# Trunk layer: mLSTM mixing, memory attention, squared-ReLU feed-forward and RMS norm

A Trainium2 kernel in Tile, and a series of changes to it. Each change is traced through the code, then its result is given.

The kernel handles the 1024 tokens in two halves of 512, mixing them with an mLSTM and with attention over 256 memory rows, and then applies a feed-forward block with squared ReLU and a final RMS norm. Operands are split into a high and a low F32R part, and `mm3` adds three matmuls into one of eight PSUM banks. The feed-forward block works on 16 pairs of row blocks with seven products each; the activated blocks formed from these products and differences of those blocks sit in the seven slots of `o.h`, go to the DRAM tile `hd`, and are read back by `right_parts`. Weights pass through rotating `raw` and `w` slots, with high parts made on the scalar engine and low parts on the vector or GPSIMD engine. Reads and writes of each tile are tracked, and the waits between engines and DMAs follow from that tracking.

## The inputs

The reference program's inputs, by name, type and shape:

~~~text
x: float32 [1, 1024, 1024]
mem: float32 [1, 256, 1024]
positions: int32 [1, 1024]
mem_norm: float32 [1024]
w_mem_kv: float32 [1024, 512]
norm_mix0: float32 [1024]
w_in0: float32 [1024, 2568]
b_igate0: float32 [4]
b_fgate0: float32 [4]
w_conv0: float32 [4, 768]
w_hnorm0: float32 [4, 192]
w_out0: float32 [1024, 1024]
norm_ffn0: float32 [1024]
w_ff1_0: float32 [1024, 4096]
w_ff2_0: float32 [4096, 1024]
norm_mix1: float32 [1024]
w_in1: float32 [1024, 928]
w_qnorm1: float32 [384]
w_uq1: float32 [384, 1152]
w_kvnorm1: float32 [256]
w_ukv1: float32 [256, 1536]
w_out1: float32 [1024, 1024]
norm_ffn1: float32 [1024]
w_ff1_1: float32 [1024, 4096]
w_ff2_1: float32 [4096, 1024]
final_norm: float32 [1024]
~~~

## The kernel

This version passes the check below. Parts that the changes do not touch are left out, as marked.

~~~python
from contextlib import ExitStack
import concourse.bass as bass
import concourse.tile as tile
from concourse import mybir
from concourse.masks import make_identity
from concourse._compat import with_exitstack
F32 = mybir.dt.float32
F32R = mybir.dt.float32r
AF = mybir.ActivationFunctionType
ALU = mybir.AluOpType
AX = mybir.AxisListType
P = 128
D = 1024
KB = D // P
S = 1024
HT = 512
TPH = HT // P
NMEM = 256
H = 4
DK = 96
DV = 192
VA = DV + 2
VCOL = 2 * DV + 4
DFF = 4096
NPAIR = DFF // (2 * P)
NCH = NPAIR // 2
EPS = 1e-6
SQK = 0.25 * DK ** -0.5
SMEM = 64 ** -0.5
@with_exitstack
def trunk_kernel(ctx, tc, a, out):
    nc = tc.nc
    V, A, G, T = nc.vector, nc.scalar, nc.gpsimd, nc.tensor
    const = ctx.enter_context(tc.tile_pool(name="const", bufs=1))
    wpool = ctx.enter_context(tc.tile_pool(name="w", bufs=1))
    qkx = ctx.enter_context(tc.tile_pool(name="qkx", bufs=2))
    cm = ctx.enter_context(tc.tile_pool(name="cm", bufs=2))
    psum = ctx.enter_context(tc.tile_pool(name="ps", bufs=8, space=bass.MemoryType.PSUM))
    dram = ctx.enter_context(tc.tile_pool(name="dr", bufs=2, space=bass.MemoryType.DRAM))
    def ps(name):
        return psum.tile([P, 512], F32, tag="ps", name=name)
    small = const.tile([P, 4 * KB + 32], F32, name="small")
    nc.scalar.dma_start(small[:, :4 * KB + 24], a["cols"])
    ones = const.tile([P, P], F32, name="ones")
    V.memset(ones, 1.0)
    spare = const.tile([P, 1], F32, name="spare")
# ... lines 47 to 50 left out
    ident = const.tile([P, P], F32, name="ident")
    make_identity(nc, ident)
    tri = const.tile([P, P], F32, name="tri")
    G.affine_select(tri, ones, pattern=[[1, P]], compare_op=ALU.is_ge, fill=0.0,
                    base=0, channel_multiplier=-1)
    last = cm.tile([P, P], F32, name="last", bufs=1)
    G.affine_select(last, ones, pattern=[[0, P]], compare_op=ALU.is_ge, fill=0.0,
                    base=-(P - 1), channel_multiplier=1)
    ones_r = cm.tile([P, P], F32R, name="ones_r", bufs=1)
    V.tensor_copy(ones_r, ones)
    mhalf = const.tile([P, 16], F32, name="mhalf")
    V.memset(mhalf, -0.5)
    g_mix, g_mem, g_ffn, g_fin = (small[:, i * KB:(i + 1) * KB] for i in range(4))
    taps = small[:, 4 * KB:4 * KB + 24].rearrange("p (b j) -> p b j", j=4)
    gbias = const.tile([P, 2 * H], F32, name="gbias")
    xa = const.tile([P, 2, KB, HT], F32R, name="xa")
    def load_w(src, n, name, pool=None, engine=G):
        raw = wpool.tile([P, 512], F32, tag="raw", name=f"r_{name}", bufs=4)
        nc.sync.dma_start(raw[:, :n], src)
        if pool:
            w = pool.tile([P, 2, 2, 512], F32R, tag="hb", name=f"w_{name}", bufs=10)
            w = w[:, :, 0]
        else:
            w = wpool.tile([P, 2, 512], F32R, tag="w", name=f"w_{name}", bufs=5)
        A.activation(w[:, 0, :n], raw[:, :n], AF.Copy)
        i = engine.tensor_tensor(w[:, 1, :n], raw[:, :n], w[:, 0, :n], ALU.subtract)
        if engine is V:
            tc.keep_in_program_order(i)
        return w
    def mm3(out, lh, ll, rh, rl, start, stop, goes_on=False):
        T.matmul(out, lhsT=lh, rhs=rh, start=start, stop=False, skip_group_check=goes_on)
        T.matmul(out, lhsT=lh, rhs=rl, start=False, stop=False, skip_group_check=goes_on)
        T.matmul(out, lhsT=ll, rhs=rh, start=False, stop=stop, skip_group_check=goes_on)
    def split(hi, lo, src):
        A.activation(hi, src, AF.Copy)
        V.tensor_tensor(lo, src, hi, ALU.subtract)
    def split_scaled(hi, lo, src, col):
        A.activation(hi, src, AF.Copy, scale=col)
        V.scalar_tensor_tensor(lo, src, col, hi, ALU.mult, ALU.subtract)
    def add_square(acc, src, first, nm):
        n = src.shape[-1]
        if first:
            A.activation(acc[:, :n], src, AF.Square)
        else:
            sq = cm.tile([P, HT], F32, tag="tmp", name=f"sq_{nm}")
            A.activation(sq[:, :n], src, AF.Square)
            V.tensor_tensor(acc[:, :n], acc[:, :n], sq[:, :n], ALU.add)
    def rms(acc, n, nm, parts=None):
        nb = n // 32
        p = ps(f"ssq_{nm}")
        if parts:
            split(*parts, acc[:, :n])
            for i in range(2):
                T.matmul(p[:, :n], lhsT=ones_r, rhs=parts[i], start=i == 0, stop=i == 1)
        else:
            T.matmul(p[:, :n], lhsT=ones, rhs=acc[:, :n], start=True, stop=True)
        t = cm.tile([P, HT], F32, tag="tmp", name=f"rt_{nm}")
        V.transpose(t[:, :n], p[:, :n])
        c = cm.tile([P, 2, 16], F32, tag="rms_c", name=f"rc_{nm}")
        tv = t[:, :n].rearrange("p (b i) -> p b i", i=32)
        V.tensor_scalar(c[:, 0, :nb], tv[:, :, 0], 1.0 / D, EPS, ALU.mult, ALU.add)
        G.tensor_tensor(c[:, 1, :nb], c[:, 0, :nb], mhalf[:, :nb], ALU.pow)
        r = cm.tile([P, HT], F32, tag="rms_r", name=f"rr_{nm}")
        V.transpose(r[:, :n], c[:, 1, :nb].unsqueeze(2).broadcast_to([P, nb, 32]))
        return r, c[:, 1, :]
    def fast_rms(sums, n, nm):
        nb = n // 32
        p = ps(f"ssq_{nm}")
        for i, (o, s) in enumerate(sums):
            st["sum_end"] = T.matmul(p[:, :n], lhsT=o, rhs=s, start=i == 0, stop=i == len(sums) - 1).ins
        t = cm.tile([P, HT], F32, tag="tmp", name=f"rt_{nm}")
        V.transpose(t[:, :n], p[:, :n])
        c = cm.tile([P, 88], F32, tag="rms_o", name=f"rc_{nm}")[:, :48].rearrange("p (i b) -> p i b", i=3)
# ... lines 124 to 130 left out
        r = cm.tile([P, HT], F32, tag="rms_r", name=f"rr_{nm}")
        V.transpose(r[:, :n], y.unsqueeze(2).broadcast_to([P, nb, 32]))
        return r
    def rms_cols(c, n, nm):
        nt = n // P
        r = cm.tile([P, TPH], F32, tag="rms_k", name=f"rk_{nm}")
        cv = c[:, :4 * nt].rearrange("p (t q) -> p t q", q=4)
        for q in range(4):
            V.tensor_copy(r[32 * q:32 * q + 32, :nt], cv[32 * q:32 * q + 32, :, q])
        return r
    x1d = dram.tile([2, P, KB, HT], F32, tag="x1d", name="x1d", bufs=1)
    hd = dram.tile([NPAIR, P, 7, HT], F32, tag="hd", name="hd", bufs=1)
    later = []
    def wait(n):
        for _ in range(n):
            yield
    def run(dense, side=(), every=1, finish=True):
        side = iter(side)
        for i, _ in enumerate(dense):
            if i % every == every - 1:
                next(side, None)
            if later:
                later.pop(0)()
        if finish:
            for _ in side:
                pass
    def seq(*gens):
        for g in gens:
            yield from g
    att = ExitStack()
    mem = att.enter_context(tc.tile_pool(name="mem", bufs=1))
    at = att.enter_context(tc.tile_pool(name="at", bufs=1))
    kbd = mem.tile([P, 2, 2, 2 * NMEM], F32R, name="kbd")
    vmem = mem.tile([P, 2, 2, 2, 3, 64], F32R, name="vmem")
    halo = at.tile([P, 6, 3], F32, name="halo")
    whn = at.tile([P, H * DV], F32, name="whn")
    st = {}
    def load_x(h, k):
        raw = wpool.tile([P, HT], F32, tag="xr", name=f"x{h}{k}", bufs=2)
        nc.sync.dma_start(raw, a["xT"][h, :, k])
        if h == 0 and k < 2:
            col = g_mix[:, k:k + 1]
            V.tensor_scalar(xa[:, 0, k], raw, col, None, ALU.mult)
            V.scalar_tensor_tensor(xa[:, 1, k], raw, col, xa[:, 0, k], ALU.mult, ALU.subtract)
        else:
            split_scaled(xa[:, 0, k], xa[:, 1, k], raw, g_mix[:, k:k + 1])
        return raw
    def conv(h, b, qk):
        d = b + b // 3
        raw = qk[:, d]
        acc = at.tile([P, HT], F32, tag="cacc", name=f"ca{h}{b}", bufs=2)
# ... lines 182 to 190 left out
        th = cm.tile([P, HT], F32, tag="tmp", name=f"ct{h}{b}")
# ... lines 192 to 195 left out
    def project_qk(h):
        qk = qkx.tile([P, 8, HT], F32, tag="qk", name=f"qk{h}")
        st["qk", h] = qk
        acc = cm.tile([P, HT], F32, tag="acc", name=f"acc{h}")
# ... lines 200 to 224 left out
    def project_v(h):
        gi = at.tile([P, H, TPH], F32, tag="gi", name=f"gi{h}")
        gf = at.tile([P, H, TPH], F32, tag="gf", name=f"gf{h}")
        vs = []
        for t in range(TPH):
            v = at.tile([P, H, VA], F32, tag="v", name=f"v{h}{t}", bufs=4)
# ... lines 231 to 251 left out
    def project_o(h, nxt=None):
        gs = [at.tile([P, H, DV], F32, tag="g", name=f"g{h}{t}", bufs=4) for t in range(TPH)]
        st["g", h] = gs
        after = []
        hr = at.tile([P, TPH], F32, tag="hr", name=f"hr{h}", bufs=2)
# ... lines 257 to 279 left out
    def project_qmem(h):
        qm = mem.tile([P, 2, 2, HT], F32R, tag="qm", name=f"qm{h}")
        st["qm", h] = qm
        for b in range(2):
            p = ps(f"qm{h}{b}")
            for u in range(2):
                w = load_w(a["w_qm"][b, u], 512, f"qm{h}{b}{u}")
                for kk in range(4):
                    k = 4 * u + kk
                    c = slice(kk * P, (kk + 1) * P)
                    mm3(p, w[:, 0, c], w[:, 1, c], xa[:, 0, k], xa[:, 1, k], k == 0, k == KB - 1)
                if u == 0:
                    yield
            t = at.tile([P, HT], F32, tag="cacc", name=f"qmt{h}{b}", bufs=2)
            V.tensor_tensor(t, p, st["rbc", h], ALU.mult)
            split(qm[:, b, 0], qm[:, b, 1], t)
            yield
    def memory_load():
        xm = qkx.tile([P, KB, 2, NMEM], F32R, tag="qk", name="xm")
        acc = cm.tile([P, HT], F32, tag="acc", name="accm")
        for k in range(KB):
            raw = wpool.tile([P, HT], F32, tag="xr", name=f"xm{k}", bufs=2)
            nc.sync.dma_start(raw[:, :NMEM], a["memT"][:, k])
            split_scaled(xm[:, k, 0], xm[:, k, 1], raw[:, :NMEM], g_mem[:, k:k + 1])
            add_square(acc, raw[:, :NMEM], k == 0, f"m{k}")
            yield
        st["xm"] = xm, acc
    def memory_kv():
        xm, acc = st["xm"]
        zero = at.tile([P, HT], F32, tag="cacc", name="zero", bufs=2)
        V.memset(zero, 0.0)
        pk = []
        for b in range(2):
            p = ps(f"mk{b}")
            pk.append(p)
            for u in range(2):
                w = load_w(a["w_mk"][b, u], 512, f"mk{b}{u}")
                for kk in range(4):
                    k = 4 * u + kk
                    cc = slice(kk * P, (kk + 1) * P)
                    mm3(p[:, :NMEM], w[:, 0, cc], w[:, 1, cc], xm[:, k, 0], xm[:, k, 1], k == 0, k == KB - 1)
                if (b, u) == (1, 0):
                    rbc, c = rms(acc, NMEM, "m", [kbd[:, 1, i, :NMEM] for i in range(2)])
                    rk = rms_cols(c, NMEM, "m")
                yield
        for b, p in enumerate(pk):
            t = at.tile([P, HT], F32, tag="cacc", name=f"mkt{b}", bufs=2)
            V.tensor_tensor(t[:, :NMEM], p[:, :NMEM], rbc[:, :NMEM], ALU.mult)
            for e in range(2):
                rows = slice(64 * e, 64 * e + 64)
                own = slice(NMEM * e, NMEM * e + NMEM)
                oth = slice(NMEM * (1 - e), NMEM * (1 - e) + NMEM)
                A.activation(kbd[rows, b, :, oth], zero[rows].rearrange("p (i m) -> p i m", i=2), AF.Copy)
                A.activation(kbd[rows, b, 0, own], t[rows, :NMEM], AF.Copy)
                V.tensor_tensor(kbd[rows, b, 1, own], t[rows, :NMEM], kbd[rows, b, 0, own], ALU.subtract)
        for t in range(2):
            for j in range(2):
                A.activation(vmem[:, t, j, :, 1], zero[:, :2 * 64].rearrange("p (b d) -> p b d", b=2), AF.Copy)
        pv = [ps(f"mv{t}") for t in range(2)]
        for u in range(4):
            w = load_w(a["w_mv"][u], 512, f"mv{u}")
            for kk in range(2):
                k = 2 * u + kk
                cc = slice(kk * NMEM, (kk + 1) * NMEM)
                for t in range(2):
                    c = slice(t * P, (t + 1) * P)
                    mm3(pv[t][:, :NMEM], xm[:, k, 0, c], xm[:, k, 1, c], w[:, 0, cc], w[:, 1, cc],
                        k == 0, k == KB - 1)
            if u < 3:
                yield
        for t in range(2):
            s = at.tile([P, HT], F32, tag="cacc", name=f"mvt{t}", bufs=2)
            V.tensor_scalar(s[:, :NMEM], pv[t][:, :NMEM], rk[:, t:t + 1], None, ALU.mult)
            s = s[:, :NMEM].rearrange("p (b e d) -> p b e d", b=2, e=2)
            for b in range(2):
                split(vmem[:, t, 0, b, 0::2], vmem[:, t, 1, b, 0::2], s[:, b])
        yield
    def gates(h):
        n = H * TPH
        fl = lambda t: t.rearrange("p h c -> p (h c)")
        nt = lambda nm, bufs=1: at.tile([P, n], F32, tag=nm, name=f"{nm}{h}", bufs=bufs)
        f, ii = fl(st["gf", h]), fl(st["gi", h])
        e, u, l, a_c = nt("ge"), nt("gu"), nt("gl"), nt("ga", 2)
        bp, end = (at.tile([P, 2 * n], F32, tag=nm, name=f"{nm}{h}") for nm in ("gbp", "gend"))
# ... lines 364 to 370 left out
        V.scalar_tensor_tensor(l, f, 0.0, l, ALU.min, ALU.subtract)
        yield from wait(3)
        p = ps(f"gb{h}")
        T.matmul(p[:, 0:n], lhsT=tri, rhs=l, start=True, stop=True)
        V.tensor_copy(b_s, p[:, 0:n])
        V.tensor_tensor(a_c, ii, b_s, ALU.subtract)
        yield from wait(2)
        pt = ps(f"ga{h}")
        T.transpose(pt[:n, :P], in_=a_c, identity=ident)
        aT = cm.tile([P, HT], F32, tag="tmp", name=f"gaT{h}")[:n, :2 * P].rearrange("p (i j) -> p i j", i=2)
        V.tensor_copy(aT[:, 0], pt[:n, :P])
        V.tensor_tensor_scan(aT[:, 1], aT[:, 0], aT[:, 0], -3.0e38, ALU.max, ALU.max)
        pd = dram.tile([n, P], F32, tag="pd", name=f"pd{h}")
# ... lines 384 to 391 left out
        mp = at.tile([P, H, TPH + 1], F32, tag="mprev", name=f"mp{h}", bufs=2)
# ... lines 393 to 413 left out
    def mlstm_chunk(h, t):
# ... lines 415 to 418 left out
        m = at.tile([P, H, P], F32, tag="m", name=f"m{nm}", bufs=2)
# ... lines 420 to 422 left out
        w = at.tile([P, H, P], F32, tag="wt", name=f"wt{nm}", bufs=2)
# ... lines 424 to 437 left out
        if c < 2 * TPH - 1:
# ... lines 439 to 441 left out
            uk = at.tile([P, H, DK], F32, tag="uk", name=f"uk{nm}", bufs=2)
# ... lines 443 to 445 left out
        C = st.get("C")
# ... lines 447 to 452 left out
        if c < 2 * TPH - 1:
            pc = [ps(f"c{nm}{j}") for j in range(2)]
            C2 = at.tile([DK, H, VA], F32, tag="C", name=f"C{nm}", bufs=2)
# ... lines 456 to 465 left out
        y, g = at.tile([P, H * DV], F32, tag="y", name=f"y{nm}", bufs=4), st["g", h][t]
        st["y", h, t] = y
        sc = at.tile([P, 5, H], F32, tag="sc", name=f"sc{nm}", bufs=2)
# ... lines 469 to 485 left out
    def scores(h, t):
        c, tok, qm = h * TPH + t, slice(t * P, (t + 1) * P), st["qm", h]
        cst = at.tile([P, 3, H], F32, tag="cst", name=f"cst{c}", bufs=2)
        nmax, sm, rs = (cst[:, i] for i in range(3))
        prs = []
        for b in range(2):
            own = slice(2 * b, 2 * b + 2)
            p = ps(f"cs{c}{b}")
            mm3(p, qm[:, b, 0, tok], qm[:, b, 1, tok], kbd[:, b, 0], kbd[:, b, 1], True, True)
            pv = p.rearrange("p (e m) -> p e m", e=2)
            V.tensor_reduce(nmax[:, own], pv, AX.X, ALU.max)
            V.tensor_scalar(nmax[:, own], nmax[:, own], -SMEM, None, ALU.mult)
            pr = at.tile([P, 2, NMEM], F32, tag="pr", name=f"pr{c}{b}", bufs=2)
            for e in range(2):
                i = 2 * b + e
                A.activation(pr[:, e], pv[:, e], AF.Exp, bias=nmax[:, i:i + 1], scale=SMEM,
                             accum_out=sm[:, i:i + 1])
            V.reciprocal(rs[:, own], sm[:, own])
            for e in range(2):
                V.tensor_scalar(pr[:, e], pr[:, e], rs[:, 2 * b + e:2 * b + e + 1], None, ALU.mult)
            prs.append(pr)
        return prs
    def transposes(h, t, prs, pT):
        for b in range(2):
            pt = ps(f"ct{h * TPH + t}{b}")
            for e in range(2):
                for mb in range(2):
                    j = 2 * e + mb
                    T.transpose(pt[:, j * P:(j + 1) * P], in_=prs[b][:, e, mb * P:(mb + 1) * P], identity=ident)
            tok = slice(t % 2 * P, t % 2 * P + P)
            split(pT[:, 4 * b:4 * b + 4, 0, tok], pT[:, 4 * b:4 * b + 4, 1, tok],
                  pt.rearrange("p (j t) -> p j t", t=P))
    def values(h, t, pT):
        po = ps(f"co{h * TPH + t}")
        for b in range(2):
            o = po[:, b * 2 * P:(b + 1) * 2 * P]
            for e in range(2):
                for mb in range(2):
                    v = [vmem[:, mb, i, b].rearrange("p a d -> p (a d)")[:, 64 * e:64 * e + P] for i in range(2)]
                    j = 4 * b + 2 * e + mb
                    mm3(o, v[0], v[1], pT[:, j, 0], pT[:, j, 1], j % 4 == 0, j % 4 == 3)
        tok = slice((t - 1) * P, (t + 1) * P)
        V.tensor_copy(st["ym", h][:, :, tok], po.rearrange("p (b t) -> p b t", b=2))
    def tiles(h):
        st["ym", h] = at.tile([P, 2, HT], F32, tag="ym", name=f"ym{h}", bufs=2)
        pT = qkx.tile([P, 2 * H, 2, 2 * P], F32R, tag="qk", name=f"pT{h}")
        prs = scores(h, 0)
        yield from wait(3 - h)
        for t in range(TPH):
            transposes(h, t, prs, pT)
            if t < TPH - 1:
                prs = scores(h, t + 1)
            yield from wait(2)
            if t % 2:
                yield from wait(1)
                values(h, t, pT)
    def transpose_y(h, k):
        if k < 6:
            p = ps(f"yt{h}{k}")
            for t in range(TPH):
                T.transpose(p[:, t * P:(t + 1) * P], in_=st["y", h, t][:, k * P:(k + 1) * P], identity=ident)
        else:
            p = st["ym", h][:, k - 6]
        split(xa[:, 0, k], xa[:, 1, k], p)
    def project_out(h, nxt=None):
        acc = cm.tile([P, HT], F32, tag="acc", name=f"facc{h}")
        st["facc", h] = acc
        for b in range(KB):
            res = wpool.tile([P, HT], F32, tag="xr", name=f"res{h}{b}", bufs=2)
            nc.sync.dma_start(res, a["xT"][h, :, b])
            p = ps(f"wo{h}{b}")
            for u in range(2):
                w = load_w(a["w_out"][b, u], 512, f"wo{h}{b}{u}")
                for kk in range(4):
                    k = 4 * u + kk
                    c = slice(kk * P, (kk + 1) * P)
                    mm3(p, w[:, 0, c], w[:, 1, c], xa[:, 0, k], xa[:, 1, k], k == 0, k == KB - 1)
                if b == KB - 1 and nxt:
                    for k in range(4 * u, 4 * u + 4):
                        nxt(k)
                if u == 0:
                    yield
            if b == 0:
                x1 = st["x1", h] = qkx.tile([P, KB, HT], F32, tag="qk", name=f"x1{h}")
            V.tensor_tensor(x1[:, b], p, res, ALU.add)
            if h and b == KB - 1:
                sq = st["last_sq"] = cm.tile([P, HT], F32, tag="tmp", name="sq_last")
                st["squared"] = A.activation(sq, x1[:, b], AF.Square).ins
            else:
                add_square(acc, x1[:, b], b == 0, f"f{h}{b}")
            if b % 2:
                nc.sync.dma_start(x1d[h, :, b - 1:b + 1], x1[:, b - 1:b + 1])
            yield
    chunks = lambda h: seq(*(mlstm_chunk(h, t) for t in range(TPH)))
    run(project_qk(0))
    nc.sync.dma_start(gbias, a["gbias"].partition_broadcast(P))
    nc.sync.dma_start(whn, a["whn"].partition_broadcast(P))
    run(project_v(0), memory_load())
    run(seq(memory_kv(), project_qmem(0)), seq(wait(4), gates(0)))
    run(project_o(0), tiles(0))
    run(seq(project_qk(1), project_v(1)), chunks(0), every=2)
    rest = seq(gates(1), tiles(1), chunks(1))
    run(seq(project_qmem(1), project_o(1, lambda k: transpose_y(0, k))), rest, finish=False)
    run(project_out(0, lambda k: transpose_y(1, k)), rest)
    att.close()
    fp = ctx.enter_context(tc.tile_pool(name="ff", bufs=1))
    def right_tile(nm):
        return fp.tile([P, 2, 2, HT], F32R, tag="hb", name=nm, bufs=10)
    B11, B21, B22, T1, T2 = ([right_tile(f"{nm}_{k}") for k in range(2)] for nm in ("B11", "B21", "B22", "T1", "T2"))
    T3, T4 = ([xa[:, :, k:k + 2] for k in (b, b + 2)] for b in (0, 4))
    gain = lambda b: g_ffn[:, b:b + 1]
    ORDER = ("1", "2", "6", "5", "7", "4", "3")
    def w_parts(pool, srcs, nm, homes=None, on=None):
        raw = {}
        def load(key):
            tag, bufs = ("xr", 2) if key == "22" else ("raw", 4)
            r = wpool.tile([P, 512], F32, tag=tag, name=f"r_{nm}{key}", bufs=bufs)
            nc.sync.dma_start(r, srcs[key])
            raw[key] = r
        for key in srcs:
            if not homes:
                load(key)
            elif key in homes:
                raw[key] = homes[key]
                nc.sync.dma_start(raw[key], srcs[key])
        sums, made = {}, {}
        def comb(key, x, y, op):
            t = pool.tile([P, 512], F32, tag="sum", name=f"{key}_{nm}", bufs=3)
            i = (on or G).tensor_tensor(t, x, y, op)
            if on:
                tc.keep_in_program_order(i)
            sums[key] = t
            return t
        def add_up():
            comb("S1", raw["21"], raw["22"], ALU.add)
            comb("S2", sums["S1"], raw["11"], ALU.subtract)
        if homes:
            add_up()
            comb("S3", raw["11"], raw["21"], ALU.subtract)
        def get(i):
            if i not in made:
                made[i] = make(i, on or lows)
            return made[i]
        lows = None
        def again(*keys):
            nonlocal lows
            lows = V
            for key in keys:
                load(key)
        get.again = again
        def make(i, lows):
# ... lines 637 to 640 left out
            elif i == "6":
                if "S2" not in sums:
                    add_up()
                src = sums["S2"]
            elif i == "5":
                src = sums["S1"]
            elif i == "7":
                src = sums.get("S3") or comb("S3", raw["11"], raw["21"], ALU.subtract)
            elif i == "4":
                src = raw["22"]
            else:
                src = comb("S4", raw["12"], sums["S2"], ALU.subtract)
            w = wpool.tile([P, 2, 512], F32R, tag="w", name=f"w{i}_{nm}", bufs=5)
            A.activation(w[:, 0], src, AF.Copy)
            engine = lows or (V if i in "36" else G)
            low = engine.tensor_tensor(w[:, 1], src, w[:, 0], ALU.subtract)
            if lows:
                tc.keep_in_program_order(low)
            return w
        return get
    def pair_parts(p, homes=None, on=None):
        return w_parts(fp, {f"{i + 1}{j + 1}": a["w_ff1"][2 * p + i, j] for i in range(2) for j in range(2)},
                       f"a{p}", homes, on)
    x0, dense = st["x1", 0], project_out(1)
    hraw = [fp.tile([P, 2, HT], F32, tag="hraw", name=f"hs_{i}", bufs=2) for i in range(2)]
    for i, _ in enumerate(dense):
        if i == 4:
            r = rms(st["facc", 0], HT, "f0", [T2[0][:, i, 0] for i in range(2)])[0]
            tc.keep_in_program_order(A.preload_act_table_set("natural_log_exp_and_others"))
        if i >= 6 and i < 14:
            b = i - 6
            V.scalar_tensor_tensor(x0[:, b], x0[:, b], gain(b), r, ALU.mult, ALU.mult)
            t = (B11 if b < 4 else B21)[b % 4 // 2][:, :, b % 2]
            split(t[:, 0], t[:, 1], x0[:, b])
        if i == 8:
            a0 = pair_parts(0, {"21": hraw[1][:, 0], "22": hraw[1][:, 1], "11": hraw[0][:, 1]})
            a0.again()
    x1_ = st["x1", 1]
    def other_half():
        r = fast_rms([(ones, st["facc", 1]), (ones, st["last_sq"])], HT, "f1")
        keep = tc.keep_in_program_order
        def high(dst, b, src):
            A.activation(dst[b // 2][:, 0, b % 2], src, AF.Copy)
        def low(dst, b, src):
            keep(V.tensor_tensor(dst[b // 2][:, 1, b % 2], src, dst[b // 2][:, 0, b % 2], ALU.subtract))
        def norm(k):
            keep(V.scalar_tensor_tensor(x1_[:, k], x1_[:, k], gain(k), r, ALU.mult, ALU.mult))
        def t1(b):
            keep(V.tensor_tensor(x0[:, b], x1_[:, b], x0[:, b], ALU.subtract))
            high(T1, b, x0[:, b])
# ... lines 691 to 721 left out
        for b in range(4):
            keep(V.tensor_tensor(x0[:, b + 4], x0[:, b + 4], x0[:, b], ALU.subtract))
            high(T4, b, x0[:, b + 4])
            high(B22, b, x1_[:, b + 4])
# ... lines 726 to 733 left out
            yield
    right = {"1": B11, "2": B21, "6": T2, "5": T1, "7": T3, "4": T4, "3": B22}
    SLOT = {i: n for n, i in enumerate(ORDER)}
    def product1(bank, w, i, start):
        r = right[i]
        for k in range(4):
            c = slice(k * P, (k + 1) * P)
            mm3(bank, w[:, 0, c], w[:, 1, c], r[k // 2][:, 0, k % 2], r[k // 2][:, 1, k % 2],
                start and k == 0, k == 3, not start)
    def squared_relu(dst, src=None):
        src = dst if src is None else src
        V.scalar_tensor_tensor(dst, src, 0.0, src, ALU.max, ALU.mult)
    class Pair:
        pass
    BEGUN = 6
    def early():
        pairs = [Pair() for _ in range(BEGUN)]
        units, steps = {}, None
        def unit(u):
            if u < 2 * BEGUN:
                units[u] = load_w(a["w_ff1"][u // 2 * 2, u % 2], 512, f"e{u}", engine=G if u < 5 else V)
            elif u - 2 * BEGUN < 3:
                a0("657"[u - 2 * BEGUN])
        def sum_up(o):
            tc.keep_in_program_order(V.tensor_tensor(o.s0, o.s0, o.Y, ALU.add))
        for u in range(3):
            unit(u)
        with tc.issue_after(st["squared"]):
            for u in range(3, 5):
                unit(u)
        for j in range(2 * BEGUN):
            o = pairs[j // 2]
            if j % 2 == 0:
                o.p, o.X = j // 2, ps(f"fX{j // 2}")
                product1(o.X, units.pop(j), "1", True)
                if o.p:
                    tag = ("acc", "acc", "tmp", "tmp", "rms_r")[o.p - 1]
                    o.s0 = cm.tile([P, HT], F32, tag=tag, name=f"hs{o.p}")
                else:
                    o.s0 = hraw[0][:, 0]
                A.activation(o.s0, o.X, AF.Copy)
            else:
                o.Y = ps(f"fY{o.p}")
                if j == 1:
                    steps = other_half()
                    next(steps)
                    with tc.issue_after(st["sum_end"]):
                        product1(o.Y, units.pop(j), "2", True)
                else:
                    product1(o.Y, units.pop(j), "2", True)
            n = 4
            if j:
                unit(j + 4)
                n -= 1
            if j >= 2 and j % 2 == 0:
                sum_up(pairs[j // 2 - 1])
                n -= 1
            if j >= 2:
                for _ in range(n):
                    next(steps, None)
        return pairs, steps, sum_up
    def first_part(p):
        o = begun.get(p) or Pair()
        o.w = pair_parts(p, on=V if p == 1 else None) if p else a0
        if p not in begun:
            o.p, o.X, o.Y, o.Z = p, ps(f"fX{p}"), None, None
            product1(o.X, o.w("1"), "1", True)
        if p > 1:
            o.h = qkx.tile([P, 7, HT], F32, tag="qk", name=f"hq{p}")
            o.s = [o.h[:, SLOT[i]] for i in "173"]
        elif p:
            o.s = [None, hraw[1][:, 1], cm.tile([P, HT], F32, tag="rms_r", name="hs_1")]
        else:
            o.s = [None, hraw[0][:, 1], hraw[1][:, 0]]
        if p in begun:
            o.s[0] = o.s0
        else:
            A.activation(o.s[0], o.X, AF.Copy)
        return o
    def second_part(o):
        if o.p not in begun:
            o.Y = ps(f"fY{o.p}")
            product1(o.Y, o.w("2"), "2", True)
            V.tensor_tensor(o.s[0], o.s[0], o.Y, ALU.add)
            squared_relu(o.s[0])
    def third_part(o):
        product1(o.X, o.w("6"), "6", False)
        A.activation(o.s[1], o.X, AF.Copy)
    def product5(o):
        o.Z = ps(f"fZ{o.p}")
        product1(o.Z, o.w("5"), "5", True)
    def relu_square(dst, src):
        A.activation(dst, src, AF.Relu)
        A.activation(dst, dst, AF.Square)
    def product7(o):
        product1(o.X, o.w("7"), "7", False)
        A.activation(o.s[2], o.X, AF.Copy)
    def sixth_part(o):
        if o.p < 2:
            o.h = qkx.tile([P, 7, HT], F32, tag="qk", name=f"hq{o.p}")
        else:
            product7(o)
        h22 = o.h[:, SLOT["3"]]
        V.tensor_tensor(h22, o.s[2], o.Z, ALU.add)
        if o.p in begun:
            relu_square(o.h[:, SLOT["1"]], o.s[0])
            relu_square(h22, h22)
        else:
            squared_relu(h22)
    def fourth_part(o):
        product1(o.X, o.w("4"), "4", False)
        h21 = o.h[:, SLOT["2"]]
        A.activation(h21, o.X, AF.Relu)
        A.activation(h21, h21, AF.Square)
    def fifth_part(o):
        product1(o.Z, o.w("3"), "3", False)
        h12 = o.h[:, SLOT["7"]]
        V.tensor_tensor(h12, o.s[1], o.Z, ALU.add)
        if o.p in begun:
            relu_square(h12, h12)
        else:
            squared_relu(h12)
        if o.p < NPAIR - 2:
            h11, h21, t2, t1, _, t4, h22 = (o.h[:, n] for n in range(7))
            V.tensor_tensor(t1, h12, h11, ALU.subtract)
            V.tensor_tensor(h12, h22, h12, ALU.subtract)
            V.tensor_tensor(t2, h22, t1, ALU.subtract)
            V.tensor_tensor(t4, h21, t2, ALU.subtract)
            nc.sync.dma_start(hd[o.p], o.h)
        else:
            for n in (0, 1, 4, 6):
                nc.sync.dma_start(hd[o.p, :, n], o.h[:, n])
    begun, steps, sum_up = early()
    begun, old = {o.p: o for o in begun}, None
    def go_on(n):
        for _ in range(n):
            next(steps, None)
    for p in range(NPAIR):
        cur = first_part(p)
        if p == 0:
            cur.w.again("12", "22")
            third_part(cur)
            sum_up(begun[BEGUN - 1])
            go_on(4)
            product5(cur)
# ... lines 879 to 907 left out
    def load_x1(h):
        x1.append(qkx.tile([P, KB, HT], F32, tag="qk", name=f"xo{h}"))
        for b in range(0, KB, 4):
            nc.sync.dma_start(x1[h][:, b:b + 2], x1d[h, :, b:b + 2])
        for b in range(2, KB, 4):
            nc.sync.dma_start(x1[h][:, b:b + 2], x1d[h, :, b:b + 2])
    def right_parts(c, n):
        raw = fp.tile([P, 2, HT], F32, tag="hraw", name=f"hr{c}{n}", bufs=2)
        nc.sync.dma_start(raw, hd[2 * c:2 * c + 2, :, n].rearrange("q p t -> p q t"))
        t = right_tile(f"hb{c}{n}")
        split(t[:, 0], t[:, 1], raw)
        return t
    def product2(banks, w, r, start):
        for e in range(2):
            for k in range(2):
                c = slice((2 * e + k) * P, (2 * e + k + 1) * P)
                mm3(banks[e], w[:, 0, c], w[:, 1, c], r[:, 0, k], r[:, 1, k], start and k == 0, k == 1, not start)
    def add_out(i, h, o, banks):
        for e in range(2):
            x = x1[h][:, 4 * i + o.ob + e]
            V.tensor_tensor(x, x, banks[e], ALU.add)
    def two(nm, o):
        return [ps(f"{nm}{o.c}{o.ob}{e}") for e in range(2)]
    def quarter_first(c, q, rights):
        o = Pair()
        o.c, o.ob, o.r = c, 2 * q, rights
        o.w = w_parts(fp, {f"{i + 1}{j + 1}": a["w_ff2"][c, q, i, j] for i in range(2) for j in range(2)}, f"b{c}{q}")
        o.X = two("gX", o)
        if "1" not in rights:
            rights["1"] = right_parts(c, SLOT["1"])
        product2(o.X, o.w("1"), rights["1"], True)
        add_out(0, 0, o, o.X)
        return o
    def step(o, i):
# ... lines 942 to 947 left out
        elif i == "6":
            product2(o.X, o.w(i), o.r[i], False)
            add_out(0, 1, o, o.X)
        elif i == "5":
# ... lines 952 to 954 left out
        elif i == "7":
            product2(o.X, o.w(i), o.r[i], False)
            add_out(1, 1, o, o.X)
        elif i == "4":
            product2(o.X, o.w(i), o.r[i], False)
            add_out(1, 0, o, o.X)
        else:
            product2(o.Z, o.w(i), o.r[i], False)
            add_out(0, 1, o, o.Z)
    last_pair, old = old, None
    for c in range(NCH - 1):
        rights = {}
        for q in range(2):
            if c == 0 and q == 0:
                rights["1"] = right_parts(c, SLOT["1"])
                load_x1(0)
            cur = quarter_first(c, q, rights)
            if c == 0 and q == 0:
                fourth_part(last_pair)
                rights["2"] = right_parts(c, SLOT["2"])
# ... lines 975 to 986 left out
    def last_chunk():
        c = NCH - 1
        hs = {(j, h): right_parts(c, n) for (j, h), n in
              {(0, 0): 0, (1, 0): 1, (0, 1): 4, (1, 1): 6}.items()}
        ws, waiting, outs, late = {}, None, [], []
        for h, t0, n in ((0, 0, HT), (1, 0, HT // 2), (1, HT // 2, HT // 2)):
            tok = slice(t0, t0 + n)
            acc = cm.tile([P, HT], F32, tag="acc", name=f"oacc{h}{t0}")
            for b in range(KB):
# ... lines 996 to 1011 left out
                else:
                    sq = fp.tile([P, HT], F32, tag="sum", name=f"sq_o{h}{t0}{b}", bufs=3)
                    A.activation(sq[:, :n], x, AF.Square)
                    late.append(sq)
                if waiting and b == 3:
                    outs.append(finish(*waiting))
            while outs:
                outs.pop()()
            if not late:
                late = fp.tile([P, 2, 2, HT], F32R, tag="hb", name=f"sum_o{h}{t0}", bufs=10)[:, 0]
# ... lines 1022 to 1025 left out
            waiting, late = (h, t0, n, late), []
        finish(*waiting)()
    def finish(h, t0, n, sums):
        tok = slice(t0, t0 + n)
        r = fast_rms(sums, n, f"o{h}{t0}")
        on_pool = {(0, 0): range(KB), (1, 0): (0, 1, 3, 4, 5, 7), (1, HT // 2): (3, 7)}[h, t0]
        def write():
            for b in range(KB):
                o = x1[h][:, b, tok]
                A.activation(o, o, AF.Copy, scale=g_fin[:, b:b + 1])
                (G if b in on_pool else V).tensor_tensor(o, o, r[:, :n], ALU.mult)
                if b % 2:
                    nc.sync.dma_start(out[h, :, b - 1:b + 1, tok], x1[h][:, b - 1:b + 1, tok])
        return write
# ... lines 1040 to 1043 left out
    def halves(xT, n):
        return c(xT.reshape(KB, P, -1, n).transpose(2, 1, 0, 3))
    def blocks(w):
        n = w.shape[1] // P
        return c(w.reshape(2, 4, P, n, P).transpose(3, 0, 2, 1, 4).reshape(n, 2, P, 512))
    def cols(v):
        return v.reshape(KB, P).T
# ... lines 1051 to 1083 left out
def kernel(**inputs):
# ... lines 1085 to 1091 left out
    aps = {k: nc.dram_tensor(k, v.shape, mybir.dt.from_np(v.dtype), kind="ExternalInput").ap()
           for k, v in arrays.items()}
    out = nc.dram_tensor("out", (2, P, KB, HT), F32, kind="ExternalOutput").ap()
# ... lines 1095 to 1100 left out
~~~

## The check

Each version is built for the chip and then run in the instruction-level simulator with its race detector on. The run must end, and the outputs must be finite and agree with the reference within bounds. A version can fail by a data race (a PSUM bank conflict among them), a semaphore race, a deadlock, NaN or inf, wrong values, a read of memory that it has not written, or a refusal by the build. The simulator fills memory that was never written with NaN and refuses most reads of bytes that still belong to an earlier tile. Tile gives a tile its slot at its first write; tiles of one tag take their slots in the order in which the code first writes them, while other ready work may be reordered; a deadlock over slots is found when the kernel is built.

## Change 1, to the kernel above

~~~diff
--- before.py
+++ after.py
@@ -837,14 +837,11 @@
         V.tensor_tensor(h22, o.s[2], o.Z, ALU.add)
         if o.p in begun:
             relu_square(o.h[:, SLOT["1"]], o.s[0])
-            relu_square(h22, h22)
-        else:
-            squared_relu(h22)
+        relu_square(h22, h22)
     def fourth_part(o):
         product1(o.X, o.w("4"), "4", False)
         h21 = o.h[:, SLOT["2"]]
-        A.activation(h21, o.X, AF.Relu)
-        A.activation(h21, h21, AF.Square)
+        relu_square(h21, o.X)
     def fifth_part(o):
         product1(o.Z, o.w("3"), "3", False)
         h12 = o.h[:, SLOT["7"]]
~~~

This change squares `h22` with `relu_square` for every pair in `sixth_part`, where pairs outside `begun` used `squared_relu`, and writes the two activations of `fourth_part` as one `relu_square` call. Two things are to be checked: whether slot `"1"` of `o.h` is rectified and squared exactly once for every pair, and whether the in-place `relu_square(h22, h22)` is ordered between the add from `o.Z` and `fifth_part`'s reads.

`ORDER` gives `SLOT["1"]` the value 0, and `begun` holds pairs 0 to 5. For those, `first_part` sets `o.s[0] = o.s0`, a tile outside `o.h`; `second_part` skips its body, and `relu_square(o.h[:, SLOT["1"]], o.s[0])` writes slot 0. For pairs 6 to 15, `o.s[0]` is slot 0 itself: `second_part` adds `o.Y` and calls `squared_relu(o.s[0])`, and the test `if o.p in begun` keeps `sixth_part` away from it. Each pair's slot 0 is rectified and squared once.

`h22` is slot 6. `V.tensor_tensor(h22, o.s[2], o.Z, ALU.add)` writes it, the scalar engine runs Relu and Square on it in place with equal source and destination patterns, and `fifth_part` reads it in two vector subtractions. All touch one tracked tile, so each read waits for the write before it. Relu and then Square yields `max(x, 0) * x`, which is what `squared_relu` forms. In `fourth_part`, `relu_square(h21, o.X)` expands to the two removed activations on the same operands.

Verdict: it passes the check.

Result: the version passed the check.

## Change 2, on top of change 1

~~~diff
--- before.py
+++ after.py
@@ -838,18 +838,18 @@
         if o.p in begun:
             relu_square(o.h[:, SLOT["1"]], o.s[0])
         relu_square(h22, h22)
+        for n in (0, 6):
+            nc.sync.dma_start(hd[o.p, :, n], o.h[:, n])
     def fourth_part(o):
         product1(o.X, o.w("4"), "4", False)
         h21 = o.h[:, SLOT["2"]]
         relu_square(h21, o.X)
+        nc.sync.dma_start(hd[o.p, :, 1], o.h[:, 1])
     def fifth_part(o):
         product1(o.Z, o.w("3"), "3", False)
         h12 = o.h[:, SLOT["7"]]
-        V.tensor_tensor(h12, o.s[1], o.Z, ALU.add)
-        if o.p in begun:
-            relu_square(h12, h12)
-        else:
-            squared_relu(h12)
+        st["h12"] = V.tensor_tensor(h12, o.s[1], o.Z, ALU.add).ins
+        relu_square(h12, h12)
         if o.p < NPAIR - 2:
             h11, h21, t2, t1, _, t4, h22 = (o.h[:, n] for n in range(7))
             V.tensor_tensor(t1, h12, h11, ALU.subtract)
~~~

This change adds stores of slots 0, 6 and 1 of `o.h` to `hd` in `sixth_part` and `fourth_part`, keeps `fifth_part`'s stores, and squares every `h12` with `relu_square`. Two things are to be checked: whether slots 0, 6 and 1 hold their final values when the added stores read them, and whether both stores to one part of `hd` are ordered with each other and with `right_parts`.

`SLOT` puts `"1"` at 0, `"2"` at 1 and `"3"` at 6. Slot 6 has had its add and both activations when `for n in (0, 6):` is reached, and `relu_square(h21, o.X)` fills slot 1 directly above its store. Slot 0 is filled two lines above that loop for pairs 0 to 5; for pairs 6 to 15 it is `o.s[0]`, written by `first_part` and squared in `second_part`. `fifth_part` writes only slots 2 to 5 (`t2`, `t1`, `h12`, `t4`), so it changes none of the three. It also stores all three again, so the last value of each slot reaches `hd`.

`hd` is a tracked DRAM tile. The Trainium skill, in "DMA: Bandwidth & Descriptors", says that a shared queue does not order two DMAs and that the full completion count does. The repeated store overlaps the earlier one, so the write-after-write dependency makes it wait for that count. The load in `right_parts` depends on the writers of its elements in the same way, and `h12`'s add, Relu, Square and subtractions follow one another through `o.h`.

Verdict: it passes the check.

Result: the version passed the check.

## Change 3, on top of change 1

This one passes the check and is taken as given; a later change starts from it.

~~~diff
--- before.py
+++ after.py
@@ -64,6 +64,14 @@
     taps = small[:, 4 * KB:4 * KB + 24].rearrange("p (b j) -> p b j", j=4)
     gbias = const.tile([P, 2 * H], F32, name="gbias")
     xa = const.tile([P, 2, KB, HT], F32R, name="xa")
+    queue = []
+    def first_part_of(dst, src):
+        if queue:
+            with tc.issue_after(queue.pop()):
+                i = A.activation(dst, src, AF.Copy)
+            queue.append(i.ins)
+        else:
+            A.activation(dst, src, AF.Copy)
     def load_w(src, n, name, pool=None, engine=G):
         raw = wpool.tile([P, 512], F32, tag="raw", name=f"r_{name}", bufs=4)
         nc.sync.dma_start(raw[:, :n], src)
@@ -72,15 +80,15 @@
             w = w[:, :, 0]
         else:
             w = wpool.tile([P, 2, 512], F32R, tag="w", name=f"w_{name}", bufs=5)
-        A.activation(w[:, 0, :n], raw[:, :n], AF.Copy)
+        first_part_of(w[:, 0, :n], raw[:, :n])
         i = engine.tensor_tensor(w[:, 1, :n], raw[:, :n], w[:, 0, :n], ALU.subtract)
         if engine is V:
             tc.keep_in_program_order(i)
         return w
-    def mm3(out, lh, ll, rh, rl, start, stop, goes_on=False):
-        T.matmul(out, lhsT=lh, rhs=rh, start=start, stop=False, skip_group_check=goes_on)
-        T.matmul(out, lhsT=lh, rhs=rl, start=False, stop=False, skip_group_check=goes_on)
-        T.matmul(out, lhsT=ll, rhs=rh, start=False, stop=stop, skip_group_check=goes_on)
+    def mm3(out, lh, ll, rh, rl, start, stop, goes_on=False, keep=lambda i: None):
+        keep(T.matmul(out, lhsT=lh, rhs=rh, start=start, stop=False, skip_group_check=goes_on))
+        keep(T.matmul(out, lhsT=lh, rhs=rl, start=False, stop=False, skip_group_check=goes_on))
+        keep(T.matmul(out, lhsT=ll, rhs=rh, start=False, stop=stop, skip_group_check=goes_on))
     def split(hi, lo, src):
         A.activation(hi, src, AF.Copy)
         V.tensor_tensor(lo, src, hi, ALU.subtract)
@@ -595,14 +603,21 @@
     T3, T4 = ([xa[:, :, k:k + 2] for k in (b, b + 2)] for b in (0, 4))
     gain = lambda b: g_ffn[:, b:b + 1]
     ORDER = ("1", "2", "6", "5", "7", "4", "3")
-    def w_parts(pool, srcs, nm, homes=None, on=None):
+    BEGUN = 6
+    def w_parts(pool, srcs, nm, homes=None, on=None, both=None, on_v="36"):
         raw = {}
         def load(key):
             tag, bufs = ("xr", 2) if key == "22" else ("raw", 4)
             r = wpool.tile([P, 512], F32, tag=tag, name=f"r_{nm}{key}", bufs=bufs)
             nc.sync.dma_start(r, srcs[key])
             raw[key] = r
+        if both is not None:
+            r = pool.tile([P, 2, 512], F32, tag="hraw", name=f"r_{nm}", bufs=2)
+            nc.sync.dma_start(r, both.rearrange("i p c -> p i c"))
+            raw["11"], raw["21"] = r[:, 0], r[:, 1]
         for key in srcs:
+            if key in raw:
+                continue
             if not homes:
                 load(key)
             elif key in homes:
@@ -651,8 +666,8 @@
             else:
                 src = comb("S4", raw["12"], sums["S2"], ALU.subtract)
             w = wpool.tile([P, 2, 512], F32R, tag="w", name=f"w{i}_{nm}", bufs=5)
-            A.activation(w[:, 0], src, AF.Copy)
-            engine = lows or (V if i in "36" else G)
+            first_part_of(w[:, 0], src)
+            engine = lows or (V if i in on_v else G)
             low = engine.tensor_tensor(w[:, 1], src, w[:, 0], ALU.subtract)
             if lows:
                 tc.keep_in_program_order(low)
@@ -660,7 +675,8 @@
         return get
     def pair_parts(p, homes=None, on=None):
         return w_parts(fp, {f"{i + 1}{j + 1}": a["w_ff1"][2 * p + i, j] for i in range(2) for j in range(2)},
-                       f"a{p}", homes, on)
+                       f"a{p}", homes, on, a["w_ff1"][2 * p:2 * p + 2, 0] if p > 1 else None,
+                       "3645" if p < BEGUN else "36")
     x0, dense = st["x1", 0], project_out(1)
     hraw = [fp.tile([P, 2, HT], F32, tag="hraw", name=f"hs_{i}", bufs=2) for i in range(2)]
     for i, _ in enumerate(dense):
@@ -739,13 +755,12 @@
         for k in range(4):
             c = slice(k * P, (k + 1) * P)
             mm3(bank, w[:, 0, c], w[:, 1, c], r[k // 2][:, 0, k % 2], r[k // 2][:, 1, k % 2],
-                start and k == 0, k == 3, not start)
-    def squared_relu(dst, src=None):
-        src = dst if src is None else src
-        V.scalar_tensor_tensor(dst, src, 0.0, src, ALU.max, ALU.mult)
+                start and k == 0, k == 3, not start, tc.keep_in_program_order)
+    def relu_square(dst, src):
+        A.activation(dst, src, AF.Relu)
+        A.activation(dst, dst, AF.Square)
     class Pair:
         pass
-    BEGUN = 6
     def early():
         pairs = [Pair() for _ in range(BEGUN)]
         units, steps = {}, None
@@ -758,9 +773,9 @@
             tc.keep_in_program_order(V.tensor_tensor(o.s0, o.s0, o.Y, ALU.add))
         for u in range(3):
             unit(u)
-        with tc.issue_after(st["squared"]):
-            for u in range(3, 5):
-                unit(u)
+        queue.append(st["squared"])
+        for u in range(3, 5):
+            unit(u)
         for j in range(2 * BEGUN):
             o = pairs[j // 2]
             if j % 2 == 0:
@@ -815,16 +830,13 @@
             o.Y = ps(f"fY{o.p}")
             product1(o.Y, o.w("2"), "2", True)
             V.tensor_tensor(o.s[0], o.s[0], o.Y, ALU.add)
-            squared_relu(o.s[0])
+            relu_square(o.s[0], o.s[0])
     def third_part(o):
         product1(o.X, o.w("6"), "6", False)
         A.activation(o.s[1], o.X, AF.Copy)
     def product5(o):
         o.Z = ps(f"fZ{o.p}")
         product1(o.Z, o.w("5"), "5", True)
-    def relu_square(dst, src):
-        A.activation(dst, src, AF.Relu)
-        A.activation(dst, dst, AF.Square)
     def product7(o):
         product1(o.X, o.w("7"), "7", False)
         A.activation(o.s[2], o.X, AF.Copy)
@@ -846,10 +858,7 @@
         product1(o.Z, o.w("3"), "3", False)
         h12 = o.h[:, SLOT["7"]]
         V.tensor_tensor(h12, o.s[1], o.Z, ALU.add)
-        if o.p in begun:
-            relu_square(h12, h12)
-        else:
-            squared_relu(h12)
+        relu_square(h12, h12)
         if o.p < NPAIR - 2:
             h11, h21, t2, t1, _, t4, h22 = (o.h[:, n] for n in range(7))
             V.tensor_tensor(t1, h12, h11, ALU.subtract)
@@ -959,6 +968,7 @@
             product2(o.Z, o.w(i), o.r[i], False)
             add_out(0, 1, o, o.Z)
     last_pair, old = old, None
+    queue.clear()
     for c in range(NCH - 1):
         rights = {}
         for q in range(2):
~~~

## Change 4, on top of change 3

~~~diff
--- before.py
+++ after.py
@@ -107,9 +107,10 @@
         nb = n // 32
         p = ps(f"ssq_{nm}")
         if parts:
-            split(*parts, acc[:, :n])
-            for i in range(2):
-                T.matmul(p[:, :n], lhsT=ones_r, rhs=parts[i], start=i == 0, stop=i == 1)
+            split(*parts, acc)
+            terms = [x[:, c:c + n] for x in parts for c in range(0, HT, n)]
+            for i, x in enumerate(terms):
+                T.matmul(p[:, :n], lhsT=ones_r, rhs=x, start=i == 0, stop=i == len(terms) - 1)
         else:
             T.matmul(p[:, :n], lhsT=ones, rhs=acc[:, :n], start=True, stop=True)
         t = cm.tile([P, HT], F32, tag="tmp", name=f"rt_{nm}")
@@ -165,6 +166,16 @@
     def seq(*gens):
         for g in gens:
             yield from g
+    def turns(*gens):
+        gens = [iter(g) for g in gens]
+        while gens:
+            for g in list(gens):
+                try:
+                    next(g)
+                except StopIteration:
+                    gens.remove(g)
+                else:
+                    yield
     att = ExitStack()
     mem = att.enter_context(tc.tile_pool(name="mem", bufs=1))
     at = att.enter_context(tc.tile_pool(name="at", bufs=1))
@@ -302,20 +313,32 @@
             V.tensor_tensor(t, p, st["rbc", h], ALU.mult)
             split(qm[:, b, 0], qm[:, b, 1], t)
             yield
+    def memory_zeros():
+        zero = at.tile([P, HT], F32, tag="cacc", name="zero", bufs=2)
+        V.memset(zero, 0.0)
+        for b in range(2):
+            for e in range(2):
+                rows = slice(64 * e, 64 * e + 64)
+                oth = slice(NMEM * (1 - e), NMEM * (1 - e) + NMEM)
+                A.activation(kbd[rows, b, :, oth], zero[rows].rearrange("p (i m) -> p i m", i=2), AF.Copy)
+        for t in range(2):
+            for j in range(2):
+                A.activation(vmem[:, t, j, :, 1], zero[:, :2 * 64].rearrange("p (b d) -> p b d", b=2), AF.Copy)
     def memory_load():
         xm = qkx.tile([P, KB, 2, NMEM], F32R, tag="qk", name="xm")
         acc = cm.tile([P, HT], F32, tag="acc", name="accm")
-        for k in range(KB):
+        for k in range(0, KB, 2):
             raw = wpool.tile([P, HT], F32, tag="xr", name=f"xm{k}", bufs=2)
-            nc.sync.dma_start(raw[:, :NMEM], a["memT"][:, k])
-            split_scaled(xm[:, k, 0], xm[:, k, 1], raw[:, :NMEM], g_mem[:, k:k + 1])
-            add_square(acc, raw[:, :NMEM], k == 0, f"m{k}")
+            nc.sync.dma_start(raw.rearrange("p (k m) -> p k m", m=NMEM), a["memT"][:, k:k + 2])
+            for i in range(2):
+                split_scaled(xm[:, k + i, 0], xm[:, k + i, 1], raw[:, i * NMEM:(i + 1) * NMEM],
+                             g_mem[:, k + i:k + i + 1])
+            yield
+            add_square(acc, raw, k == 0, f"m{k}")
             yield
         st["xm"] = xm, acc
     def memory_kv():
         xm, acc = st["xm"]
-        zero = at.tile([P, HT], F32, tag="cacc", name="zero", bufs=2)
-        V.memset(zero, 0.0)
         pk = []
         for b in range(2):
             p = ps(f"mk{b}")
@@ -327,7 +350,8 @@
                     cc = slice(kk * P, (kk + 1) * P)
                     mm3(p[:, :NMEM], w[:, 0, cc], w[:, 1, cc], xm[:, k, 0], xm[:, k, 1], k == 0, k == KB - 1)
                 if (b, u) == (1, 0):
-                    rbc, c = rms(acc, NMEM, "m", [kbd[:, 1, i, :NMEM] for i in range(2)])
+                    parts = wpool.tile([P, 2, 512], F32R, tag="w", name="sums_m", bufs=5)
+                    rbc, c = rms(acc, NMEM, "m", [parts[:, i] for i in range(2)])
                     rk = rms_cols(c, NMEM, "m")
                 yield
         for b, p in enumerate(pk):
@@ -336,13 +360,8 @@
             for e in range(2):
                 rows = slice(64 * e, 64 * e + 64)
                 own = slice(NMEM * e, NMEM * e + NMEM)
-                oth = slice(NMEM * (1 - e), NMEM * (1 - e) + NMEM)
-                A.activation(kbd[rows, b, :, oth], zero[rows].rearrange("p (i m) -> p i m", i=2), AF.Copy)
                 A.activation(kbd[rows, b, 0, own], t[rows, :NMEM], AF.Copy)
                 V.tensor_tensor(kbd[rows, b, 1, own], t[rows, :NMEM], kbd[rows, b, 0, own], ALU.subtract)
-        for t in range(2):
-            for j in range(2):
-                A.activation(vmem[:, t, j, :, 1], zero[:, :2 * 64].rearrange("p (b d) -> p b d", b=2), AF.Copy)
         pv = [ps(f"mv{t}") for t in range(2)]
         for u in range(4):
             w = load_w(a["w_mv"][u], 512, f"mv{u}")
@@ -543,7 +562,7 @@
             transposes(h, t, prs, pT)
             if t < TPH - 1:
                 prs = scores(h, t + 1)
-            yield from wait(2)
+            yield from wait(3 - h)
             if t % 2:
                 yield from wait(1)
                 values(h, t, pT)
~~~

This change loads memory blocks two at a time, sums their squares over a full-width `acc`, places the split sums in a `w` tile, moves zero fills into `memory_zeros`, and adds `turns`. Two things are to be checked: whether every part of `kbd` and `vmem` that `scores` and `values` read has been written, and whether the `terms` in `rms` cover each column of `acc` once for both callers.

`kbd` holds 512 columns per `b` and part. In `memory_kv`, rows 64e to 64e+63 now receive only the columns `own`, 256e to 256e+255. The copies into `oth` have moved to `memory_zeros`, a name new in this diff, which defines it and never calls it; the `run` calls are unchanged. The scratch use of `kbd[:, 1, i, :NMEM]` has moved to `parts`. Rows 0 to 63 of columns 256 to 511, and rows 64 to 127 of columns 0 to 255, stay unwritten.

In `rms`, the memory call has `n` = 256, so `c` takes 0 and 256 and two parts give four terms; `add_square(acc, raw, ...)` fills all 512 columns of `acc`. The call with `HT` gives two terms of 512. Each column is counted once.

`tiles(0)` begins with `scores(h, 0)`, whose `mm3` reads `kbd[:, b, 0]` over all 128 rows and 512 columns, half of it unwritten. The middle block of `vmem` is unwritten too, but `values` first runs at `t` = 1, after these scores. A chip would multiply leftover bytes here.

Verdict: it reads memory that it has not written, or goes out of bounds.

Result: the version read memory that it had not written, or went out of bounds.

~~~text
RuntimeError: Attempt to read data for sbuf tensor kbd_110 (id: 16) accessed memory that's partially uninitialized
~~~

## Change 5, to the kernel above

~~~diff
--- before.py
+++ after.py
@@ -848,21 +848,17 @@
     def fifth_part(o):
         product1(o.Z, o.w("3"), "3", False)
         h12 = o.h[:, SLOT["7"]]
-        V.tensor_tensor(h12, o.s[1], o.Z, ALU.add)
-        if o.p in begun:
-            relu_square(h12, h12)
-        else:
-            squared_relu(h12)
+        st["h12"] = V.tensor_tensor(h12, o.s[1], o.Z, ALU.add).ins
+        relu_square(h12, h12)
         if o.p < NPAIR - 2:
             h11, h21, t2, t1, _, t4, h22 = (o.h[:, n] for n in range(7))
             V.tensor_tensor(t1, h12, h11, ALU.subtract)
             V.tensor_tensor(h12, h22, h12, ALU.subtract)
             V.tensor_tensor(t2, h22, t1, ALU.subtract)
             V.tensor_tensor(t4, h21, t2, ALU.subtract)
-            nc.sync.dma_start(hd[o.p], o.h)
-        else:
-            for n in (0, 1, 4, 6):
-                nc.sync.dma_start(hd[o.p, :, n], o.h[:, n])
+            nc.sync.dma_start(hd[o.p, :, 2:6], o.h[:, 2:6])
+        else:
+            nc.sync.dma_start(hd[o.p, :, 4], o.h[:, 4])
     begun, steps, sum_up = early()
     begun, old = {o.p: o for o in begun}, None
     def go_on(n):
~~~

This change squares every `h12` with `relu_square`, records the add in `st["h12"]`, and narrows `fifth_part`'s stores to slots 2 to 5 of `o.h`, or slot 4 for the last two pairs. Two things are to be checked: whether every slot of `hd` that `right_parts` reads is written by some store, and whether the in-place squaring of `h12` is ordered before the subtractions and stores.

`SLOT` numbers the seven products 0 to 6, with `"1"` at 0, `"2"` at 1, `"7"` at 4 and `"3"` at 6. The removed stores carried all seven slots for pairs 0 to 13, and slots 0, 1, 4 and 6 for pairs 14 and 15. Their replacements carry `o.h[:, 2:6]`, which is slots 2 to 5, and slot 4 alone. The diff adds no store where slots 0, 6 and 1 are finished. These three slots of `hd` lose their writer for every pair.

`h12` is slot 4 of the tracked tile `o.h`. The vector add writes it, Relu and Square rewrite it in place, and the subtractions and the store read it afterwards, each waiting on the write before it. This order holds.

At `c` = 0 the chunk loop calls `right_parts(c, SLOT["1"])`, whose DMA reads slot 0 of pairs 0 and 1 from `hd`. Every element of that source is unwritten, so the load meets only the simulator's NaN fill. On a chip, stale HBM bytes would enter `product2`.

Verdict: it produces NaN or inf.

Result: the version produced NaN or inf.

~~~text
NonfiniteError: hd_103 has 131072 nan elements, 100%
~~~
